# A change to a kernel

A Trainium2 kernel in raw Bass. Each change is traced through the code before it is run; then its result is given, and at the end why.

## The inputs

From the reference program:

~~~python
D_MODEL = 2048
BATCH = 1
SEQ = 512
DEPTH = 1
CHUNK = 64
D_RNN = D_MODEL
LRU_HEADS = 8
LRU_BLOCK = D_RNN // LRU_HEADS
LRU_C = 8.0
CONV_W = 4
D_POOL = D_MODEL // 2
POOL_WINDOWS = (2, 4, 8, 16)
POOL_GROUPS = len(POOL_WINDOWS)
POOL_GW = D_POOL // POOL_GROUPS
N_BRANCH = 2
D_IN = 2 * D_RNN + D_POOL + N_BRANCH * D_MODEL
D_FF = 5632
FFN_CONV_W = 3
N_ADA = 6
EPS = 1e-6
kernel_name = "hybrid_rglru_pool_streaming_trunk"
_drawn_inputs = setup_inputs
def setup_inputs(seed: int = 0) -> dict:
    key = jax.random.key(seed)
    ks = jax.random.split(key, 32)
    L, D = DEPTH, D_MODEL
    f32 = jnp.float32
    def nrm(k, shape, fan_in, mult=1.0):
        return jax.random.normal(k, shape, f32) * (mult * fan_in ** -0.5)
    def small(k, shape, s=0.02):
        return jax.random.normal(k, shape, f32) * s
    u = jax.random.uniform(ks[10], (L, D_RNN), f32, 0.9, 0.999)
    sig = u ** (1.0 / LRU_C)
    lam = jnp.log(sig) - jnp.log1p(-sig)
    return {
        "x": jax.random.normal(ks[0], (BATCH, SEQ, D), f32),
        "c": jax.random.normal(ks[1], (BATCH, D), f32),
        "ada_w": nrm(ks[2], (L, D, N_ADA * D), D, 0.5),
        "ada_b": small(ks[3], (L, N_ADA * D)),
        "norm_mix_g": 1.0 + small(ks[4], (L, D)),
        "w_in": nrm(ks[5], (L, D, D_IN), D),
        "b_in": small(ks[6], (L, D_IN)),
        "conv_w": nrm(ks[7], (L, CONV_W, D_RNN), CONV_W),
        "conv_b": small(ks[8], (L, D_RNN)),
        "lru_wa": nrm(ks[9], (L, LRU_HEADS, LRU_BLOCK, LRU_BLOCK), LRU_BLOCK),
        "lru_ba": small(ks[11], (L, D_RNN)),
        "lru_wx": nrm(ks[12], (L, LRU_HEADS, LRU_BLOCK, LRU_BLOCK), LRU_BLOCK),
        "lru_bx": small(ks[13], (L, D_RNN)),
        "lru_lambda": lam,
        "pool_w": nrm(ks[14], (L, POOL_GROUPS, POOL_GW, POOL_GW), POOL_GW),
        "pool_b": small(ks[15], (L, D_POOL)),
        "pool_scale": 1.0 + small(ks[16], (L, D_POOL), 0.1),
        "proj_a": nrm(ks[17], (L, D_RNN, D), D_RNN),
        "proj_b": nrm(ks[18], (L, D_POOL, D), D_POOL),
        "w_out": nrm(ks[19], (L, D, D), D),
        "norm_ffn_g": 1.0 + small(ks[20], (L, D)),
        "w_up": nrm(ks[21], (L, D, 2 * D_FF), D),
        "ffn_conv_w": nrm(ks[22], (L, FFN_CONV_W, 2 * D_FF), FFN_CONV_W),
        "ffn_conv_b": small(ks[23], (L, 2 * D_FF)),
        "w_down": nrm(ks[24], (L, D_FF, D), D_FF),
        "final_g": 1.0 + small(ks[25], (D,)),
    }
def setup_inputs(seed=0):
    import zlib
    import numpy as np
    out = dict(_drawn_inputs(seed))
    spreads = {}
    factors = {'norm_mix_g': 8.0,
     'b_in': 4.934,
     'conv_b': 4.944,
     'lru_wa': 2.674,
     'lru_ba': 45.294,
     'lru_bx': 21.689,
     'pool_b': 22.136,
     'pool_scale': 3.803,
     'norm_ffn_g': 8.0,
     'ffn_conv_b': 8.0,
     'final_g': 2.718}
    for name, (base, spread) in spreads.items():
        noise = np.random.default_rng([zlib.crc32(name.encode()), seed]).standard_normal(out[name].shape)
        drawn = base * np.exp(spread * noise) if base else spread * noise
        out[name] = jnp.asarray(drawn.astype(out[name].dtype))
    for name, factor in factors.items():
        out[name] = (out[name] * factor).astype(out[name].dtype)
    return out
~~~

## The kernel

This version passes the check below. Parts that the changes do not touch are left out, as marked.

~~~python
import concourse.bass as bass
from concourse import mybir
from contextlib import ExitStack
F32 = mybir.dt.float32
F32R = mybir.dt.float32r
ALU = mybir.AluOpType
ACT = mybir.ActivationFunctionType
P = 128
KB = 1024
QT = 4
UC = 256
EPS = 1e-6
LRU_C = 8.0
WINDOWS = (2, 4, 8, 16)
PAD = 16
RAW, SPLIT = 4, 2
STAGE0 = 7
CHUNK = 2
STAGE = 4
MC = 512
class Steps:
    def __init__(self, sem):
        self.sem, self.n, self.i, self.per = sem, 0, None, 0
    def done(self, instruction):
        self.n += 1
        instruction.then_inc(self.sem, 1)
    def wait(self, engine):
        engine.wait_ge(self.sem, self.n if self.i is None else self.i * self.per + self.n)
    def loop(self, i, per):
        self.i, self.per, self.first = i, per, self.n
    def end(self, turns):
        assert self.n - self.first == self.per, (self.n - self.first, self.per)
        self.n = self.first + self.per * turns
        self.i = None
def trunk_kernel(nc, x, c, ada_w, ada_b, norm_mix_g, w_in, b_in, conv_w, conv_b, lru_wa, lru_ba, lru_wx,
                 lru_bx, lru_lambda, pool_w, pool_b, pool_scale, proj_a, proj_b, w_out, norm_ffn_g, w_up,
                 ffn_conv_w, ffn_conv_b, w_down, final_g, out):
    S, D = x.shape[1], x.shape[2]
    NT = D // P
    ST = S // P
    NQ = NT // QT
    DF = w_down.shape[1]
    GROUPS = DF // P // QT
    HEADS = lru_wa.shape[1]
    TAPS = conv_w.shape[1]
    PAIRS = NT // 2
    PT = pool_b.shape[1] // P
    GT, XP, GA, GB = NT, 2 * NT, 2 * NT + PT, 3 * NT + PT
# ... lines 49 to 51 left out
    U_PW = U_GB0 + NQ
    U_GB1 = U_PW + 2
    U_B = U_GB1 + NQ
    B_SEG = 6
    B_TURNS = 3
    EARLY = 2
    R_BLOCK = EARLY + 2 * B_TURNS
    U_B2 = U_B + 2 * B_SEG * B_TURNS
    U_R = U_B2 + 4
    R_SEG = 9
    R_HEADS = 4
    R_TURNS = HEADS // R_HEADS
    U_M = U_R + R_SEG * HEADS
    U_O = U_M + 8 * PAIRS
    U_F = U_O + 4 * PAIRS
    U_L = U_F + 16
    F_SEG = 24
    U_D = U_L + F_SEG * (GROUPS - 1)
    UNITS = U_D + 8
    TWO = R_TURNS
    def rows(w):
        return w.rearrange("(t p) n -> p t n", p=P)
# ... lines 74 to 80 left out
    resid_spill = nc.dram_tensor("resid_spill", (P, NT, S), F32, kind="Internal").ap()
    pool_spill = nc.dram_tensor("pool_spill", (P, NT, S), F32, kind="Internal").ap()
    def by_tile(v):
        return v.rearrange("a (t p) -> (a t) p", p=P)
    FT = 2 * DF // P
# ... lines 86 to 91 left out
    NP = len(packs)
# ... lines 93 to 103 left out
    with ctx:
        def sem(name):
            return ctx.enter_context(nc.semaphore(name))
        base = -(-nc.sbuf_base // 64) * 64
        top = [0]
        def at(name, shape, dt, offset):
            size = 4
            for n in shape[1:]:
                size *= n
            top[0] = max(top[0], offset + size)
            return nc.alloc_sbuf_tensor_at(name, shape, dt, offset=base + offset)
        TILE = 4 * S
        PAIR = 2 * TILE
# ... lines 117 to 148 left out
        xr = at("xr", [P, 2, S], F32, Z1)
        xr_hi = at("xr_hi", [P, 2, S], F32R, Z1 + PAIR)
        xr_lo = at("xr_lo", [P, 2, S], F32R, Z1 + 2 * PAIR)
# ... lines 152 to 155 left out
        merged = at("merged", [P, NT, S], F32, C)
# ... lines 157 to 160 left out
        W = Z1 + 7 * PAIR
        UNIT = 4 * QT * UC
# ... lines 163 to 165 left out
        K = W + (RAW + 2 * SPLIT) * UNIT
# ... lines 167 to 181 left out
        gate_a = at("gate_a", [P, 2, S], F32, K4 + 4 * MC)
        pb_in = at("pb_in", [P, 2, S], F32, K4 + 4 * MC + PAIR)
        assert base + top[0] <= nc.sbuf_usable_end, (base + top[0], nc.sbuf_usable_end)
        ps = ctx.enter_context(nc.psum_tensor("ps", [P, 8, S], F32))
        def col(name, t, n=1):
            if isinstance(t, int):
                return par[:, place[name] + t:place[name] + t + n]
            return par[:, bass.ds(t + place[name], n)]
        def cols(tensor, t, n=1):
            return tensor[:, t:t + n] if isinstance(t, int) else tensor[:, bass.ds(t, n)]
# ... lines 192 to 207 left out
        gate_ready, pb_made = sem("gate_ready"), sem("pb_made")
# ... lines 209 to 211 left out
        xr_ready, xr_hi_ready, xr_lo_ready = sem("xr_ready"), sem("xr_hi_ready"), sem("xr_lo_ready")
# ... lines 213 to 215 left out
        pb_back, merged_ready, mg_hi, mg_lo = sem("pb_back"), sem("merged_ready"), sem("mg_hi"), sem("mg_lo")
# ... lines 217 to 227 left out
        LATER = GT1 // QT
        CH = NT // CHUNK
        QC = 2 * CH
        SHARE = {b: () if b < 2 else ((0, 1), (6,))[b % 2] for b in range(2 * NQ)}
        def chunk_of(n):
            return n // CH, n % CH, n % CH in SHARE[n // CH]
        def summed(n):
            ours = sum(chunk_of(m)[2] for m in range(n + 1))
            return CHUNK * (n + 1 - ours), ours
        X_BEFORE = {1: 0, 2: 1, 3: 2, 4: 3}
        UNIT_BEFORE = {11: 0, 12: 1, 18: 2, 20: 3}
        SPLIT_FIRST = 13
        SPLIT_AFTER = (9, 13, 17)
        split_due = {QC * (q + 1) + k: 3 * q + 2 + r for q in range(NQ - 1) for r, k in enumerate(SPLIT_AFTER)}
        h_lo_due = {QC * (q + 1) + 1: q for q in range(NQ - 1)}
        B_FEED = (0, 1, 2, 3)
        R_FEED = (0, 1, 2, 4)
        R_SUM = (1, 2, 4, 5)
        EARLY_FEED = ((U_P3, U_P3 + 1, U_P3 + 3, U_GB0), (U_GB0 + 2, U_PW + 1, U_GB1, U_GB1 + 1))
        EARLY_SUM = ((U_P3 + 1, U_P3 + 2, U_GB0, U_GB0 + 1), (U_GB0 + 3, U_GB1, U_GB1 + 1, U_GB1 + 2))
        LRU_UNITS = [U_R + R_SEG * k + 6 for k in range(R_HEADS)]
        assert sorted(u % RAW for u in LRU_UNITS) == list(range(RAW))
        def lru_extra(u):
            return sum(k % RAW == u % RAW and k <= u for k in LRU_UNITS), 1
        def win_of(p):
            return (win_a, win_b)[p % 2]
        def span(start, n):
            return slice(start, start + n) if isinstance(start, int) else bass.ds(start, n)
        block = ctx.enter_context(nc.Block())
        @block.sync
        def _(sp):
            def load(u, src, i=None, n=0, dst=None):
                if i is not None:
                    sp.wait_ge(lo_made, i * n + (u - RAW + 1))
                elif u >= RAW:
                    sp.wait_ge(lo_made, u - RAW + 1)
                sp.dma_start(w_raw[:, u % RAW] if dst is None else dst, src).then_inc(w_loaded[u % RAW], 16)
            def at_reg(v):
                return v if isinstance(v, int) else sp.snap(v)
            def win(tile, q):
                return win_v[:, q * QT:(q + 1) * QT, span(at_reg(tile * P), UC)]
            def ada0(n):
                blk, k = first_blocks[n // CH], n % CH
                if n >= STAGE0:
                    rows_done, shares_done = summed(n - STAGE0)
                    if chunk_of(n - STAGE0)[2]:
                        sp.wait_ge(shared0, shares_done)
                    else:
                        sp.wait_ge(mac0, rows_done)
                sp.dma_start(ada_stage0[:, n % STAGE0], ada_v[:, k * CHUNK:(k + 1) * CHUNK, blk * MC:(blk + 1) * MC]
                             ).then_inc(ada0_in[n % STAGE0], 16)
            def p_unit(u):
                return win(XP + 2 * (u % 3), u // 3) if u < U_P3 else win(XP + 6, u - U_P3)
# ... lines 281 to 313 left out
            def proj_b_unit(j, k):
                return pb_v[:, k * QT:(k + 1) * QT, span(at_reg(j * UC), UC)]
# ... lines 316 to 338 left out
            def out_unit(k, d):
                return wout_v[:, k * QT:(k + 1) * QT, span(at_reg(d * UC), UC)]
# ... lines 341 to 352 left out
            def up(q, g, p):
                return wup_v[:, q * QT:(q + 1) * QT, span(at_reg(g * (QT * P) + ((p // 2) * UC + (p % 2) * DF)), UC)]
            def down(d, g):
                return wdn_v[:, span(at_reg(g * QT), QT), d * UC:(d + 1) * UC]
# ... lines 357 to 390 left out
        def _(pe):
            def products(u, outs, hi, lo, ks=range(QT), start=True, stop=True, slot_of=None, last=True, i=None, n=0,
                         wait=True, tile_ready=None, tile0=0):
                if wait:
                    pe.wait_ge(lo_made, u + 1 if i is None else i * n + (u + 1))
                s = u % SPLIT
                order = [(m, a) for m in range(len(outs)) for a in range(len(ks))]
                if tile_ready is not None:
                    order.sort(key=lambda ma: ma[1])
                for m, a in order:
                        o, k = outs[m], ks[a]
                        if tile_ready is not None and m == 0:
                            pe.wait_ge(tile_ready, tile0 + k + 1)
                        block_of = k if slot_of is None else slot_of[a]
                        wh = w_hi[:, s, block_of, m * P:(m + 1) * P]
                        wl = w_lo[:, s, block_of, m * P:(m + 1) * P]
                        pe.matmul(o, wh, hi(k), start=start and a == 0, stop=False)
                        pe.matmul(o, wh, lo(k), start=False, stop=False)
                        mm = pe.matmul(o, wl, hi(k), start=False, stop=stop and a == len(ks) - 1)
                if last:
                    mm.then_inc(unit_done, 1)
            def banks(b):
                return [ps[:, b], ps[:, b + 1]]
            def tiles(hi, lo, q):
                return (lambda k: hi[:, q * QT + k]), (lambda k: lo[:, q * QT + k])
            def over_model(u, b, hi, lo, i=None, n=0, nq=NQ, qs=None):
                for q in range(nq) if qs is None else qs:
                    products(u + q, banks(b), *tiles(hi, lo, q), start=q == 0, stop=q == nq - 1, i=i, n=n)
            def turn_packs(ns):
                for n in ns:
                    r = pack_rows[n]
                    mm = pe.transpose(ps[:, 4 + n // 4, (n % 4) * P:(n % 4) * P + r], pack_in[0:r, n], ident[0:r, 0:r])
                mm.then_inc(par_turned, 1)
# ... lines 424 to 434 left out
            def spread(bank):
                for s in range(ST):
                    mm = pe.matmul(ps[:, bank, s * P:(s + 1) * P], rstd_wide[:, s], ident[:], start=True, stop=True)
                mm.then_inc(rstd_spread, 1)
            def position_sums(pairs, bank, sem_):
                pe.wait_ge(sq_used, pairs)
                for s in range(ST):
                    mm = pe.matmul(ps[:, bank, s:s + 1], sq_sum[:, s * P:(s + 1) * P], ones[:, 0:1], start=True, stop=True)
                mm.then_inc(sem_, 1)
# ... lines 444 to 456 left out
            def reduce0(b):
                pe.wait_ge(mac0, summed(CH * (b + 1) - 1)[0])
                for m in range(QT):
                    mm = pe.matmul(ps[:, 6 + b % 2, b * QT + m:b * QT + m + 1], ada_acc0[:, b % 2, m * P:(m + 1) * P],
                                   ones[:, 0:1], start=not SHARE[b] and m == 0, stop=m == QT - 1)
                mm.then_inc(reduced0, 1)
            def reduce(seg, bank, i=None, segs=0):
                pe.wait_ge(mac, NT * (seg + 1) if i is None else i * (segs * NT) + NT * (seg + 1))
                for m in range(QT):
                    mm = pe.matmul(ps[:, bank, m:m + 1], ada_acc[:, m * P:(m + 1) * P], ones[:, 0:1], start=True, stop=True)
                mm.then_inc(reduced, 1)
# ... lines 468 to 492 left out
            for g, b in enumerate((2, 4, 6, 0)):
                if g == 3:
                    pe.wait_ge(gate_ready, 1)
                products(U_PW + g // 2, banks(b), (lambda k, g=g: pool_hi[:, 2 * g + k]),
                         (lambda k, g=g: pool_lo[:, 2 * g + k]), ks=range(2), slot_of=[2 * (g % 2), 2 * (g % 2) + 1],
                         last=g % 2 == 1, wait=g % 2 == 0)
            pe.wait_ge(yb_f, 1)
            over_model(U_GB1, 2, col_hi, col_lo)
# ... lines 501 to 510 left out
            with pe.Fori(0, R_TURNS) as i:
                n = R_SEG * R_HEADS
                for head in range(R_HEADS):
                    u, seg = U_R + head * R_SEG, R_BLOCK + head
                    over_model(u, 0, col_hi, col_lo, i, n, qs=(0,))
                    reduce(seg - 1, 4, i, R_HEADS)
                    over_model(u, 0, col_hi, col_lo, i, n, qs=(1, 2, 3))
                    over_model(u + 4, 2, col_hi, col_lo, i, n, qs=(0, 1))
                    pe.wait_ge(xr_lo_ready, i * R_HEADS + (head + 1))
                    for gate in range(2):
                        products(u + 6, banks(4 + 2 * gate), lambda k: xr_hi[:, k], lambda k: xr_lo[:, k], ks=range(2),
                                 slot_of=[2 * gate, 2 * gate + 1], last=gate == 1, wait=gate == 0, i=i, n=n)
                    over_model(u + 5, 2, col_hi, col_lo, i, n, qs=(2, 3))
            pe.wait_ge(gates_ready, HEADS)
            reduce(R_BLOCK + HEADS - 1, 4)
            with pe.Fori(0, PAIRS) as i:
                over_model(U_M, 0, col_hi, col_lo, i, 8)
                over_model(U_M + 4, 2, br_hi, br_lo, i, 8)
# ... lines 529 to 546 left out
            def down(u, d, i=None):
                if d >= 2:
                    base_ = 0 if i is not None else 8 * (GROUPS - 1)
                    pe.wait_ge(down_added, base_ + d - 1 if i is None else i * 8 + (d - 1))
                products(u + d, banks(4 + 2 * (d % 2)), lambda k: u_hi[:, k], lambda k: u_lo[:, k], i=i, n=F_SEG)
# ... lines 552 to 559 left out
            def turn(d):
                pe.wait_ge(scaled_ready, d + 1)
                if d >= 2:
                    pe.wait_ge(rows_ready, d - 1)
                for s in range(ST):
                    for m in range(2):
                        o = ps[:, 2 * (d % 2) + s // 2, (s % 2) * UC + m * P:(s % 2) * UC + (m + 1) * P]
                        mm = pe.transpose(o, scaled[:, d % 2, m, s * P:(s + 1) * P], ident[:])
                mm.then_inc(turned, 1)
# ... lines 569 to 580 left out
        def _(act):
            def split(u, i=None, n=0, extra=0, extra_n=0):
                need = 16 * (u // RAW + 1 + extra)
                act.wait_ge(w_loaded[u % RAW], need if i is None else i * (16 * (n // RAW + extra_n)) + need)
                if u >= SPLIT:
                    act.wait_ge(unit_done, u - 1 if i is None else i * n + (u - 1))
                act.activation(w_hi[:, u % SPLIT], w_raw[:, u % RAW], ACT.Copy).then_inc(hi_made, 1)
            def split_range(us, extra=0):
                for u in us:
                    split(u, extra=extra)
            def feed(seg, quarter, i=None, segs=0):
                for t in range(STAGE * quarter, STAGE * (quarter + 1)):
                    start = (LATER + seg) * MC if i is None else act.snap(i * (segs * MC) + (LATER + seg) * MC)
                    if seg or quarter:
                        done = NT * seg + t - STAGE + 1
                        act.wait_ge(mac, done if i is None else i * (segs * NT) + done)
                    act.dma_start(ada_stage[:, t % STAGE], ada_v[:, t, span(start, MC)]).then_inc(ada_in[t % STAGE], 16)
            def biased(outs, b, func, name, tile, sem_, count=2):
                for m in range(count):
                    a_ = act.activation(outs[m], ps[:, b + m], func, bias=col(name, tile + m), scale=1.0)
                a_.then_inc(sem_, 1)
# ... lines 602 to 606 left out
            for s in range(ST):
# ... lines 608 to 611 left out
                for q in range(NQ):
                    act.wait_ge(x_turned, NQ * s + q + 1)
                    act.activation(xT[:, QT * q:QT * (q + 1), s * P:(s + 1) * P],
                                   ps[:, q].rearrange("p (t c) -> p t c", t=QT), ACT.Copy).then_inc(xT_ready, 1)
            act.wait_ge(rstd_rows, 1)
            act.activation(row_rstd[:], row_rstd[:], ACT.Sqrt).then_inc(std_rows, 1)
            split(0)
            split(1)
            def h_quarter(q):
                act.wait_ge(mod0_ready, 2 * (q + 1))
                act.wait_ge(xn_ready, QT * (q + 1))
                def high(t):
                    act.wait_ge(h_ready, t + 1)
                    act.activation(col_hi[:, t], xn[:, t], ACT.Copy).then_inc(h_hi, 1)
                for t in range(QT * q, QT * (q + 1)):
                    act.activation(xn[:, t], xn[:, t], ACT.Identity, bias=mod[:, SH1 + t:SH1 + t + 1],
                                   scale=small["gain1"][:, t:t + 1]).then_inc(h_ready, 1)
                    if t > QT * q:
                        high(t - 1)
                high(QT * (q + 1) - 1)
# ... lines 632 to 635 left out
            def pool_in(p, b):
                if p == 0:
                    act.wait_ge(pads_ready, 2)
                else:
                    act.wait_ge(pool_f, p)
                biased([z[:, m, PAD:] for m in range(2)], b, ACT.Identity, "b_in", XP + 2 * p, z_ready)
                act.wait_ge(pool_f, p + 1)
                act.activation(pool_hi[:, 2 * p:2 * p + 2], win_of(p)[:, :, PAD:], ACT.Copy).then_inc(pool_hi_ready, 1)
            for p in range(3):
                split(9 + p + 2)
                pool_in(p, 2 * p)
            def position(u, extra=0):
                split(u + 2)
                for seg in range(EARLY):
                    if u in EARLY_FEED[seg]:
                        feed(seg, EARLY_FEED[seg].index(u))
# ... lines 652 to 656 left out
            act.wait_ge(rate_in, 1)
            act.activation(small["sig_l"][:], small["lam_abs"][:], ACT.Sigmoid, scale=-1.0).then_inc(lam_sig, 1)
            biased([gate_b[:, 0, m] for m in range(2)], 0, ACT.Sigmoid, "b_in", GB, gate_ready)
            for k in range(2):
                position(U_PW + k)
                for g in (2 * k, 2 * k + 1):
                    act.wait_ge(yb_f, g + 1)
                    act.activation(yb_hi[:, 2 * g:2 * g + 2], ybf[:], ACT.Copy).then_inc(yb_hi_ready, 1)
            for u in range(U_GB1, U_B):
                position(u)
            biased([gate_b[:, 1, m] for m in range(2)], 2, ACT.Sigmoid, "b_in", GB + 2, gate_ready)
            def store_pb(j, i=None):
                start = 2 * j if i is None else act.snap(i * 4 + 2 * j)
                act.wait_ge(pb_made, j + 1 if i is None else i * 2 + (j + 1))
                act.dma_start(pool_spill[:, span(start, 2)], pbf[:]).then_inc(spilled, 16)
            with act.Fori(0, B_TURNS) as i:
                for half in range(2):
# ... lines 674 to 686 left out
            with act.Fori(0, R_TURNS) as i:
                n = R_SEG * R_HEADS
                for head in range(R_HEADS):
                    seg, tile = R_BLOCK + head, i * (2 * R_HEADS) + 2 * head
                    nth = i * R_HEADS + (head + 1)
                    for k in range(R_SEG):
                        u = U_R + head * R_SEG + k + 2
                        split(u, i, n, *lru_extra(u))
                        if k in R_FEED:
                            feed(seg, R_FEED.index(k), i, R_HEADS)
                        if k == 3:
                            biased([z[:, m, PAD:] for m in range(2)], 0, ACT.Identity, "b_in", tile, z_ready)
                            act.wait_ge(xr_ready, nth)
                            act.activation(xr_hi[:], xr[:], ACT.Copy).then_inc(xr_hi_ready, 1)
                        if k == 6:
                            biased([decay[:, m] for m in range(2)], 4, ACT.Sigmoid, "ba", tile, r_ready)
                            biased([inp[:, m] for m in range(2)], 6, ACT.Sigmoid, "bx", tile, gates_ready)
                            act.wait_ge(gates_ready, nth)
                            for m in range(2):
                                a_ = act.activation(tanh_q[:, m], decay[:, m], ACT.Tanh, scale=cols(small["rate"], tile + m))
                            a_.then_inc(tanh_ready, 1)
                        if k == 7:
                            act.wait_ge(tanh_ready, nth)
                            for m in range(2):
                                a_ = act.activation(decay[:, m], decay[:, m], ACT.Exp, scale=cols(small["neg_rate"], tile + m))
                            a_.then_inc(decay_ready, 1)
                            act.wait_ge(decay_ready, nth)
                            act.activation(z[:, :, PAD:], decay[:], ACT.Square).then_inc(decay_sq, 1)
                        if k == 8:
                            act.wait_ge(var_ready, nth)
                            act.activation(tanh_q[:], tanh_q[:], ACT.Sqrt).then_inc(root_ready, 1)
                            biased([gelu[:, m] for m in range(2)], 2, ACT.Gelu_apprx_tanh, "b_in", tile + GT, gelu_ready)
                            act.wait_ge(ya_f, nth)
                            act.activation(br_hi[:, bass.ds(act.snap(tile), 2)], gelu[:], ACT.Copy).then_inc(ya_hi_ready, 1)
            with act.Fori(0, PAIRS) as i:
                for k in range(8):
                    split(U_M + k + 2, i, 8, TWO)
                    if k == 2:
                        act.dma_start(pb_in[:], pool_spill[:, bass.ds(act.snap(i * 2), 2)]).then_inc(pb_back, 16)
                    if k == 3:
                        biased([gate_a[:, m] for m in range(2)], 0, ACT.Sigmoid, "b_in", i * 2 + GA, gate_ready)
            def merge_hi(d):
                act.wait_ge(merged_ready, d + 1)
                act.activation(col_hi[:, 2 * d:2 * d + 2], merged[:, 2 * d:2 * d + 2], ACT.Copy).then_inc(mg_hi, 1)
            def squares(d, i=None, count=None):
                start = 2 * d if i is None else act.snap(i * 4 + 2 * d)
                act.wait_ge(x2_ready, d + 1 if i is None else i * 2 + (d + 1))
                act.activation(sq[:], resid[:, span(start, 2)], ACT.Square).then_inc(sq_ready, 1)
            merge_hi(0)
            merge_hi(1)
            for k in range(8):
                if k < 3:
                    merge_hi(2 * k + 2)
                    merge_hi(2 * k + 3)
                split(U_O + k + 2, extra=TWO)
                if k % 4 == 3:
                    squares(k // 4)
            with act.Fori(0, 3) as i:
                for half in range(2):
                    for k in range(4):
                        split(U_O + 8 + half * 4 + k + 2, i, 8, TWO)
                        if k == 3:
# ... lines 749 to 751 left out
            def h2_tile(t):
                act.wait_ge(xn2_ready, t + 1)
                act.activation(h2f[:, t % QT], h2f[:, t % QT], ACT.Identity, bias=mod[:, SH2 + t:SH2 + t + 1],
                               scale=small["gain2"][:, t:t + 1]).then_inc(h2_ready, 1)
                act.wait_ge(h2_ready, t + 1)
                act.activation(col_hi[:, t], h2f[:, t % QT], ACT.Copy).then_inc(h2_hi, 1)
            def conv_post(pair, b, nth, i, g4):
                buf = conv_l if pair % 2 else conv_a
                if pair >= 2:
                    act.wait_ge(u_lo_ready if pair % 2 else silu_ready, 1 if i is None else i * 2 + 3)
                for m in range(2):
                    tile = (2 * (pair // 2) + m + (pair % 2) * (DF // P)) + g4
                    a_ = act.activation(buf[:, m], ps[:, b + m], ACT.Identity, bias=col("ffn_b", tile), scale=col("ffn_w2", tile))
                a_.then_inc(tap_ready, 1)
                act.wait_ge(conv_ready, nth)
                if pair % 2 == 0:
                    act.activation(silu_a[:, pair // 2], conv_a[:], ACT.Silu).then_inc(silu_ready, 1)
            def u_high(pair, nth):
                act.wait_ge(uf_ready, nth)
                k = pair // 2
                act.activation(u_hi[:, 2 * k:2 * k + 2], conv_l[:], ACT.Copy).then_inc(u_hi_ready, 1)
            for t in range(QT):
                h2_tile(t)
# ... lines 775 to 791 left out
            def copy_rows(d):
                act.wait_ge(turned, d + 1)
                src = ps[:, 2 * (d % 2):2 * (d % 2) + 2].rearrange("p b (s c) -> p (b s) c", s=2)
                act.activation(rows_out[:, :, d * UC:(d + 1) * UC], src, ACT.Copy).then_inc(rows_ready, 1)
            for d in range(8):
                if U_D + d + 2 < UNITS:
# ... lines 798 to 813 left out
            for s in range(1, ST, 2):
                act.activation(rows_out[:, s], rows_out[:, s], ACT.Copy, scale=row_rstd[:, s:s + 1]).then_inc(rows_act, 1)
        @block.vector
        def _(v):
            own = Steps(steps_v)
            def split(u, i=None, n=0):
                v.wait_ge(hi_made, u + 1 if i is None else i * n + (u + 1))
                v.tensor_tensor(w_lo[:, u % SPLIT], w_raw[:, u % RAW], w_hi[:, u % SPLIT].bitcast(F32), ALU.subtract
                                ).then_inc(lo_made, 1)
            def low(out_, full, high, sem_):
                v.tensor_tensor(out_, full, high.bitcast(F32), ALU.subtract).then_inc(sem_, 1)
            def take_packs(ns, turn):
                v.wait_ge(par_turned, turn)
                for n in ns:
                    last = v.tensor_copy(par[:, n * P:n * P + pack_rows[n]], ps[:, 4 + n // 4, (n % 4) * P:(n % 4) * P + pack_rows[n]])
                last.then_inc(par_ready, 1)
# ... lines 830 to 854 left out
            def mod0(b):
                v.wait_ge(reduced0, b + 1)
                t = first_blocks[b] * QT
                if b % 2 == 0:
                    own.done(v.tensor_tensor(mod[:, t:t + QT], ps[:, 6 + b % 2, b * QT:(b + 1) * QT], col("ada_b", t, QT), ALU.add))
                    own.wait(v)
                    k = t - SC1
                    v.scalar_tensor_tensor(small["gain1"][:, k:k + QT], mod[:, t:t + QT], 1.0, col("g_mix", k, QT),
                                           ALU.add, ALU.mult).then_inc(mod0_ready, 1)
                else:
                    v.tensor_tensor(mod[:, t:t + QT], ps[:, 6 + b % 2, b * QT:(b + 1) * QT], col("ada_b", t, QT), ALU.add
                                    ).then_inc(mod0_ready, 1)
            def widen_rstd():
                own.done(v.reciprocal(row_rstd[:], row_rstd[:]))
                own.wait(v)
                for s in range(ST):
                    last = v.tensor_scalar(rstd_wide[:, s], ones[:], row_rstd[:, s:s + 1], None, ALU.mult)
                last.then_inc(rstd_cast, 1)
            def h_low(q):
                for t in range(QT * q, QT * (q + 1)):
                    v.wait_ge(h_hi, t + 1)
                    low(col_lo[:, t], xn[:, t], col_hi[:, t], h_lo)
# ... lines 877 to 923 left out
            def macs(seg, quarter, i=None, segs=0):
                for t in range(STAGE * quarter, STAGE * (quarter + 1)):
                    need = 16 * (NT // STAGE * seg + quarter + 1)
                    v.wait_ge(ada_in[t % STAGE], need if i is None else i * (16 * (NT // STAGE) * segs) + need)
                    w = ada_stage[:, t % STAGE]
                    if t == 0:
                        v.tensor_scalar(ada_acc[:], w, cact[:, 0:1], None, ALU.mult).then_inc(mac, 1)
                    else:
                        so_far = NT * seg + t
                        v.wait_ge(mac, so_far if i is None else i * (segs * NT) + so_far)
                        v.scalar_tensor_tensor(ada_acc[:], w, cact[:, t:t + 1], ada_acc[:], ALU.mult, ALU.add
                                               ).then_inc(mac, 1)
            def modulation(seg, bank, i=None, segs=0):
                t = (LATER + seg) * QT if i is None else v.snap(i * (segs * QT) + (LATER + seg) * QT)
                tb = (LATER + seg) * QT if i is None else i * (segs * QT) + (LATER + seg) * QT
                v.wait_ge(reduced, seg + 1 if i is None else i * segs + (seg + 1))
                v.tensor_tensor(mod[:, span(t, QT)], ps[:, bank, 0:QT], col("ada_b", tb, QT), ALU.add).then_inc(mod_ready, 1)
            def position(u):
                split(u + 2)
                for seg in range(EARLY):
                    if u in EARLY_SUM[seg]:
                        macs(seg, EARLY_SUM[seg].index(u))
                if u == U_GB0 + 2:
                    modulation(0, 7)
# ... lines 948 to 953 left out
            sm = small
            def step_(ins):
                own.done(ins)
                own.wait(v)
            step_(v.tensor_scalar(sm["lam_neg"][:], col("lam", 0, NT), -1.0, None, ALU.mult))
            v.tensor_tensor(sm["lam_abs"][:], sm["lam_neg"][:], col("lam", 0, NT), ALU.max).then_inc(rate_in, 1)
# ... lines 960 to 974 left out
            for k in range(2):
                position(U_PW + k)
                for g in (2 * k, 2 * k + 1):
                    if g:
                        v.wait_ge(yb_lo_ready, g)
                    for m in range(2):
                        last = v.tensor_scalar(ybf[:, m], ps[:, (2, 4, 6, 0)[g] + m], col("pool_b", 2 * g + m),
                                               col("pool_s", 2 * g + m), ALU.add, ALU.mult)
                    last.then_inc(yb_f, 1)
                    v.wait_ge(yb_hi_ready, g + 1)
                    low(yb_lo[:, 2 * g:2 * g + 2], ybf[:], yb_hi[:, 2 * g:2 * g + 2], yb_lo_ready)
            for u in range(U_GB1, U_B):
                position(u)
            def share_b(j, i=None, b=4):
                v.wait_ge(gate_ready, j + 1 if i is None else i * 2 + (j + 1))
                v.wait_ge(spilled, 16 * (j + 2) if i is None else i * 32 + 16 * (j + 2))
                v.tensor_tensor(pbf[:], ps[:, b:b + 2], gate_b[:, j % 2], ALU.mult).then_inc(pb_made, 1)
            with v.Fori(0, B_TURNS) as i:
                for half in range(2):
# ... lines 994 to 1004 left out
            with v.Fori(0, R_TURNS) as i:
                n = R_SEG * R_HEADS
                own.loop(i, R_HEADS * (TAPS - 1 + 3))
                for head in range(R_HEADS):
                    seg, tile = R_BLOCK + head, i * (2 * R_HEADS) + 2 * head
                    nth = i * R_HEADS + (head + 1)
                    for k in range(R_SEG):
                        split(U_R + head * R_SEG + k + 2, i, n)
                        if k == 1:
                            modulation(seg - 1, 4, i, R_HEADS)
                        if k in R_SUM:
                            macs(seg, R_SUM.index(k), i, R_HEADS)
                        if k == 3:
                            v.wait_ge(z_ready, i * R_HEADS + (head + 1 + len(WINDOWS)))
                            for tap in range(TAPS):
                                w_at = tile + (TAPS - 1 - tap) * NT
                                for m in range(2):
                                    src = z[:, m, PAD - tap:PAD + S - tap]
                                    if tap == 0:
                                        last = v.tensor_scalar(xr[:, m], src, col("conv_w", w_at + m), col("conv_b", tile + m),
                                                               ALU.mult, ALU.add)
                                    else:
                                        last = v.scalar_tensor_tensor(xr[:, m], src, col("conv_w", w_at + m), xr[:, m],
                                                                      ALU.mult, ALU.add)
                                if tap < TAPS - 1:
                                    step_(last)
                            last.then_inc(xr_ready, 1)
                            v.wait_ge(xr_hi_ready, nth)
                            low(xr_lo[:], xr[:], xr_hi[:], xr_lo_ready)
                        if k == 6:
                            v.wait_ge(gates_ready, nth)
                            step_(v.tensor_tensor(inp[:], inp[:], xr[:], ALU.mult))
                        if k == 7:
                            v.wait_ge(decay_sq, nth)
                            v.scalar_tensor_tensor(tanh_q[:], z[:, :, PAD:], 1.0, tanh_q[:], ALU.add, ALU.mult
                                                   ).then_inc(var_ready, 1)
                        if k == 8:
                            v.wait_ge(root_ready, nth)
                            step_(v.tensor_tensor(inp[:], inp[:], tanh_q[:], ALU.mult))
                            for m in range(2):
                                last = v.tensor_tensor_scan(z[:, m, PAD:], decay[:, m], inp[:, m], 0.0, ALU.mult, ALU.add)
                            step_(last)
                            v.wait_ge(gelu_ready, nth)
                            v.tensor_tensor(gelu[:], z[:, :, PAD:], gelu[:], ALU.mult).then_inc(ya_f, 1)
                            v.wait_ge(ya_hi_ready, nth)
                            ts = bass.ds(v.snap(tile), 2)
                            low(br_lo[:, ts], gelu[:], br_hi[:, ts], ya_lo_ready)
                own.end(R_TURNS)
            modulation(R_BLOCK + HEADS - 1, 4)
            v.wait_ge(mod_ready, R_BLOCK + HEADS)
            step_(v.scalar_tensor_tensor(sm["gain2"][:], mod[:, SC2:SC2 + NT], 1.0, col("g_ffn", 0, NT), ALU.add, ALU.mult))
            with v.Fori(0, PAIRS) as i:
                own.loop(i, 1)
                for k in range(8):
                    split(U_M + k + 2, i, 8)
                    if k == 7:
                        v.wait_ge(gate_ready, i + (PAIRS + 1))
                        step_(v.tensor_tensor(gate_a[:], ps[:, 2:4], gate_a[:], ALU.mult))
                        v.wait_ge(pb_back, i * 16 + 16)
                        v.tensor_tensor(merged[:, bass.ds(v.snap(i * 2), 2)], gate_a[:], pb_in[:], ALU.add
                                        ).then_inc(merged_ready, 1)
                own.end(PAIRS)
            def merge_lo(d):
                v.wait_ge(mg_hi, d + 1)
                low(col_lo[:, 2 * d:2 * d + 2], merged[:, 2 * d:2 * d + 2], col_hi[:, 2 * d:2 * d + 2], mg_lo)
            def add_squares(count):
                v.wait_ge(sq_ready, count)
                if not isinstance(count, int) or count > 1:
                    v.wait_ge(sq_used, count - 1)
                step_(v.tensor_tensor(sq_sum[:], sq_sum[:], sq[:, 0], ALU.add))
                v.tensor_tensor(sq_sum[:], sq_sum[:], sq[:, 1], ALU.add).then_inc(sq_used, 1)
            def add_out(d, b, i=None):
                tile = 2 * d if i is None else i * 4 + 2 * d
                for m in range(2):
                    r = resid[:, 2 * d + m] if i is None else resid[:, bass.ds(v.snap(tile + m), 1)].rearrange("p a s -> p (a s)")
                    last = v.scalar_tensor_tensor(r, ps[:, b + m], cols(mod, tile + (GT1 + m)), r, ALU.mult, ALU.add)
                last.then_inc(x2_ready, 1)
                add_squares(d + 1 if i is None else i * 2 + (d + 1))
            merge_lo(0)
            merge_lo(1)
            for k in range(8):
                if k < 3:
                    merge_lo(2 * k + 2)
                    merge_lo(2 * k + 3)
                if k == 3:
                    step_(v.memset(sq_sum[:], 0.0))
                split(U_O + k + 2)
                if k % 4 == 3:
                    v.wait_ge(resid_in[0], 16)
                    add_out(k // 4, 2 * (k // 4))
            for q in range(1, NQ):
                v.wait_ge(resid_in[q], 16)
            with v.Fori(0, 3) as i:
                own.loop(i, 2)
# ... lines 1099 to 1104 left out
            v.wait_ge(sum2, 1)
            v.tensor_scalar(row_rstd[:], ps[:, 4, 0:ST], 1.0 / D, EPS, ALU.mult, ALU.add).then_inc(var2, 1)
            v.wait_ge(std2, 1)
            widen_rstd()
            v.wait_ge(rstd_spread, 2)
            v.tensor_copy(rstd_bc[:], ps[:, 5]).then_inc(rstd_ready, 1)
            v.wait_ge(rstd_ready, 2)
            def xn2(t):
                if t >= QT:
                    v.wait_ge(h2_lo, t - QT + 1)
                v.tensor_tensor(h2f[:, t % QT], resid[:, t], rstd_bc[:], ALU.mult).then_inc(xn2_ready, 1)
            def h2_low(t):
                v.wait_ge(h2_hi, t + 1)
                low(col_lo[:, t], h2f[:, t % QT], col_hi[:, t], h2_lo)
            def conv_taps(pair, b, nth, g4):
                buf = conv_l if pair % 2 else conv_a
                v.wait_ge(tap_ready, nth)
                for tap in (1, 2):
                    for m in range(2):
                        tile = (2 * (pair // 2) + m + (pair % 2) * (DF // P)) + g4
                        last = v.scalar_tensor_tensor(buf[:, m, tap:], ps[:, b + m, 0:S - tap],
                                                      col("ffn_w1" if tap == 1 else "ffn_w0", tile), buf[:, m, tap:],
                                                      ALU.mult, ALU.add)
                    if tap == 1:
                        step_(last)
                last.then_inc(conv_ready, 1)
            def make_u(pair, nth_conv, nth_silu, nth):
                k = pair // 2
                v.wait_ge(conv_ready, nth_conv)
                v.wait_ge(silu_ready, nth_silu)
                v.tensor_tensor(conv_l[:], silu_a[:, k], conv_l[:], ALU.mult).then_inc(uf_ready, 1)
                v.wait_ge(u_hi_ready, nth)
                low(u_lo[:, 2 * k:2 * k + 2], conv_l[:], u_hi[:, 2 * k:2 * k + 2], u_lo_ready)
            def add_down(d, b=None):
                b = 4 + 2 * (d % 2) if b is None else b
                for m in range(2):
                    t = 2 * d + m
                    last = v.scalar_tensor_tensor(resid[:, t], ps[:, b + m], mod[:, GT2 + t:GT2 + t + 1],
                                                  resid[:, t], ALU.mult, ALU.add)
                last.then_inc(down_added, 1)
            xn2(0)
            for t in range(QT):
# ... lines 1147 to 1185 left out
_INS = ['x', 'c', 'ada_w', 'ada_b', 'norm_mix_g', 'w_in', 'b_in', 'conv_w', 'conv_b', 'lru_wa', 'lru_ba', 'lru_wx',
        'lru_bx', 'lru_lambda', 'pool_w', 'pool_b', 'pool_scale', 'proj_a', 'proj_b', 'w_out', 'norm_ffn_g', 'w_up',
        'ffn_conv_w', 'ffn_conv_b', 'w_down', 'final_g']
_OUTS = [((1, 512, 2048), 'float32')]
def kernel(**inputs):
# ... lines 1191 to 1196 left out
    for name in _INS:
        a = _np.ascontiguousarray(inputs[name])
        arrays[f"in_{name}_dram"] = a
        args.append(nc.dram_tensor(f"in_{name}_dram", a.shape, _mybir.dt.from_np(a.dtype), kind="ExternalInput").ap())
    for i, (shape, dtype) in enumerate(_OUTS):
        dt = _mybir.dt.from_np(_np.dtype(dtype))
        args.append(nc.dram_tensor(f"out_{i}_dram", shape, dt, kind="ExternalOutput").ap())
# ... lines 1204 to 1208 left out
~~~

## The check

Each version is built for the chip and then run in the instruction-level simulator with its race detector on. The run must end, and the outputs must be finite and agree with the reference within bounds. A version can fail by a data race, a semaphore race, a deadlock, NaN or inf, wrong values, a read of memory that it has not written, or a refusal by the build. The simulator fills memory that was never written with NaN and refuses most reads of bytes that still belong to an earlier tile.

## Change 1, to the kernel above

~~~diff
--- before.py
+++ after.py
@@ -243,6 +243,7 @@
         B_FEED = (0, 1, 2, 3)
         R_FEED = (0, 1, 2, 4)
         R_SUM = (1, 2, 4, 5)
+        MERGE_AT = {4: (0, 1), 5: (2, 3), 6: (4, 5)}
         EARLY_FEED = ((U_P3, U_P3 + 1, U_P3 + 3, U_GB0), (U_GB0 + 2, U_PW + 1, U_GB1, U_GB1 + 1))
         EARLY_SUM = ((U_P3 + 1, U_P3 + 2, U_GB0, U_GB0 + 1), (U_GB0 + 3, U_GB1, U_GB1 + 1, U_GB1 + 2))
         LRU_UNITS = [U_R + R_SEG * k + 6 for k in range(R_HEADS)]
@@ -516,10 +517,12 @@
                     reduce(seg - 1, 4, i, R_HEADS)
                     over_model(u, 0, col_hi, col_lo, i, n, qs=(1, 2, 3))
                     over_model(u + 4, 2, col_hi, col_lo, i, n, qs=(0, 1))
-                    pe.wait_ge(xr_lo_ready, i * R_HEADS + (head + 1))
-                    for gate in range(2):
-                        products(u + 6, banks(4 + 2 * gate), lambda k: xr_hi[:, k], lambda k: xr_lo[:, k], ks=range(2),
-                                 slot_of=[2 * gate, 2 * gate + 1], last=gate == 1, wait=gate == 0, i=i, n=n)
+                    for t in range(2):
+                        pe.wait_ge(xr_lo_ready, i * (2 * R_HEADS) + (2 * head + t + 1))
+                        for gate in range(2):
+                            products(u + 6, banks(4 + 2 * gate), lambda k: xr_hi[:, k], lambda k: xr_lo[:, k], ks=[t],
+                                     slot_of=[2 * gate + t], start=t == 0, stop=t == 1, last=t == gate == 1,
+                                     wait=t == gate == 0, i=i, n=n)
                     over_model(u + 5, 2, col_hi, col_lo, i, n, qs=(2, 3))
             pe.wait_ge(gates_ready, HEADS)
             reduce(R_BLOCK + HEADS - 1, 4)
@@ -692,12 +695,14 @@
                     for k in range(R_SEG):
                         u = U_R + head * R_SEG + k + 2
                         split(u, i, n, *lru_extra(u))
+                        if k == 4:
+                            for m in range(2):
+                                act.wait_ge(xr_ready, i * (2 * R_HEADS) + (2 * head + m + 1))
+                                act.activation(xr_hi[:, m], xr[:, m], ACT.Copy).then_inc(xr_hi_ready, 1)
                         if k in R_FEED:
                             feed(seg, R_FEED.index(k), i, R_HEADS)
                         if k == 3:
                             biased([z[:, m, PAD:] for m in range(2)], 0, ACT.Identity, "b_in", tile, z_ready)
-                            act.wait_ge(xr_ready, nth)
-                            act.activation(xr_hi[:], xr[:], ACT.Copy).then_inc(xr_hi_ready, 1)
                         if k == 6:
                             biased([decay[:, m] for m in range(2)], 4, ACT.Sigmoid, "ba", tile, r_ready)
                             biased([inp[:, m] for m in range(2)], 6, ACT.Sigmoid, "bx", tile, gates_ready)
@@ -718,27 +723,32 @@
                             biased([gelu[:, m] for m in range(2)], 2, ACT.Gelu_apprx_tanh, "b_in", tile + GT, gelu_ready)
                             act.wait_ge(ya_f, nth)
                             act.activation(br_hi[:, bass.ds(act.snap(tile), 2)], gelu[:], ACT.Copy).then_inc(ya_hi_ready, 1)
-            with act.Fori(0, PAIRS) as i:
-                for k in range(8):
-                    split(U_M + k + 2, i, 8, TWO)
-                    if k == 2:
-                        act.dma_start(pb_in[:], pool_spill[:, bass.ds(act.snap(i * 2), 2)]).then_inc(pb_back, 16)
-                    if k == 3:
-                        biased([gate_a[:, m] for m in range(2)], 0, ACT.Sigmoid, "b_in", i * 2 + GA, gate_ready)
             def merge_hi(d):
                 act.wait_ge(merged_ready, d + 1)
                 act.activation(col_hi[:, 2 * d:2 * d + 2], merged[:, 2 * d:2 * d + 2], ACT.Copy).then_inc(mg_hi, 1)
+            def merge_position(k, i):
+                split(U_M + k + 2, i, 8, TWO)
+                if k == 2:
+                    pair = 2 * i if isinstance(i, int) else act.snap(i * 2)
+                    act.dma_start(pb_in[:], pool_spill[:, span(pair, 2)]).then_inc(pb_back, 16)
+                if k == 3:
+                    biased([gate_a[:, m] for m in range(2)], 0, ACT.Sigmoid, "b_in", i * 2 + GA, gate_ready)
+            with act.Fori(0, PAIRS - 1) as i:
+                for k in range(8):
+                    merge_position(k, i)
+            for k in range(8):
+                merge_position(k, PAIRS - 1)
+                for d in MERGE_AT.get(k, ()):
+                    merge_hi(d)
             def squares(d, i=None, count=None):
                 start = 2 * d if i is None else act.snap(i * 4 + 2 * d)
                 act.wait_ge(x2_ready, d + 1 if i is None else i * 2 + (d + 1))
                 act.activation(sq[:], resid[:, span(start, 2)], ACT.Square).then_inc(sq_ready, 1)
-            merge_hi(0)
-            merge_hi(1)
+            merge_hi(PAIRS - 2)
             for k in range(8):
-                if k < 3:
-                    merge_hi(2 * k + 2)
-                    merge_hi(2 * k + 3)
                 split(U_O + k + 2, extra=TWO)
+                if k == 0:
+                    merge_hi(PAIRS - 1)
                 if k % 4 == 3:
                     squares(k // 4)
             with act.Fori(0, 3) as i:
@@ -1012,6 +1022,10 @@
                         split(U_R + head * R_SEG + k + 2, i, n)
                         if k == 1:
                             modulation(seg - 1, 4, i, R_HEADS)
+                        if k == 4:
+                            for m in range(2):
+                                v.wait_ge(xr_hi_ready, i * (2 * R_HEADS) + (2 * head + m + 1))
+                                low(xr_lo[:, m], xr[:, m], xr_hi[:, m], xr_lo_ready)
                         if k in R_SUM:
                             macs(seg, R_SUM.index(k), i, R_HEADS)
                         if k == 3:
@@ -1026,11 +1040,10 @@
                                     else:
                                         last = v.scalar_tensor_tensor(xr[:, m], src, col("conv_w", w_at + m), xr[:, m],
                                                                       ALU.mult, ALU.add)
+                                    if tap == TAPS - 1:
+                                        last.then_inc(xr_ready, 1)
                                 if tap < TAPS - 1:
                                     step_(last)
-                            last.then_inc(xr_ready, 1)
-                            v.wait_ge(xr_hi_ready, nth)
-                            low(xr_lo[:], xr[:], xr_hi[:], xr_lo_ready)
                         if k == 6:
                             v.wait_ge(gates_ready, nth)
                             step_(v.tensor_tensor(inp[:], inp[:], xr[:], ALU.mult))
@@ -1053,20 +1066,26 @@
             modulation(R_BLOCK + HEADS - 1, 4)
             v.wait_ge(mod_ready, R_BLOCK + HEADS)
             step_(v.scalar_tensor_tensor(sm["gain2"][:], mod[:, SC2:SC2 + NT], 1.0, col("g_ffn", 0, NT), ALU.add, ALU.mult))
-            with v.Fori(0, PAIRS) as i:
-                own.loop(i, 1)
-                for k in range(8):
-                    split(U_M + k + 2, i, 8)
-                    if k == 7:
-                        v.wait_ge(gate_ready, i + (PAIRS + 1))
-                        step_(v.tensor_tensor(gate_a[:], ps[:, 2:4], gate_a[:], ALU.mult))
-                        v.wait_ge(pb_back, i * 16 + 16)
-                        v.tensor_tensor(merged[:, bass.ds(v.snap(i * 2), 2)], gate_a[:], pb_in[:], ALU.add
-                                        ).then_inc(merged_ready, 1)
-                own.end(PAIRS)
+            def merge_position(k, i):
+                split(U_M + k + 2, i, 8)
+                if k == 7:
+                    v.wait_ge(gate_ready, i + (PAIRS + 1))
+                    step_(v.tensor_tensor(gate_a[:], ps[:, 2:4], gate_a[:], ALU.mult))
+                    v.wait_ge(pb_back, i * 16 + 16)
+                    pair = 2 * i if isinstance(i, int) else v.snap(i * 2)
+                    v.tensor_tensor(merged[:, span(pair, 2)], gate_a[:], pb_in[:], ALU.add).then_inc(merged_ready, 1)
             def merge_lo(d):
                 v.wait_ge(mg_hi, d + 1)
                 low(col_lo[:, 2 * d:2 * d + 2], merged[:, 2 * d:2 * d + 2], col_hi[:, 2 * d:2 * d + 2], mg_lo)
+            with v.Fori(0, PAIRS - 1) as i:
+                own.loop(i, 1)
+                for k in range(8):
+                    merge_position(k, i)
+                own.end(PAIRS - 1)
+            for k in range(8):
+                merge_position(k, PAIRS - 1)
+                for d in MERGE_AT.get(k, ()):
+                    merge_lo(d)
             def add_squares(count):
                 v.wait_ge(sq_ready, count)
                 if not isinstance(count, int) or count > 1:
@@ -1080,15 +1099,13 @@
                     last = v.scalar_tensor_tensor(r, ps[:, b + m], cols(mod, tile + (GT1 + m)), r, ALU.mult, ALU.add)
                 last.then_inc(x2_ready, 1)
                 add_squares(d + 1 if i is None else i * 2 + (d + 1))
-            merge_lo(0)
-            merge_lo(1)
+            merge_lo(PAIRS - 2)
             for k in range(8):
-                if k < 3:
-                    merge_lo(2 * k + 2)
-                    merge_lo(2 * k + 3)
                 if k == 3:
                     step_(v.memset(sq_sum[:], 0.0))
                 split(U_O + k + 2)
+                if k == 0:
+                    merge_lo(PAIRS - 1)
                 if k % 4 == 3:
                     v.wait_ge(resid_in[0], 16)
                     add_out(k // 4, 2 * (k // 4))
~~~

### Trace

1. The hunks, in diff order.
   - New table `MERGE_AT = {4: (0, 1), 5: (2, 3), 6: (4, 5)}`.
   - PE, LRU loop: the gate products now run tile-outer, gate-inner, with a wait on `xr_lo_ready` per tile; banks 4..7.
   - ACT, LRU loop: the `xr_hi` copy moves from k=3 to k=4, split in two, ahead of `feed`.
   - ACT, merge: `Fori(0, PAIRS)` becomes PAIRS-1 turns plus an unrolled pair 7; `merge_hi(0..5)` goes inside it at k=4..6, 6 after it, 7 after the first U_O split.
   - DVE, LRU loop: `xr_lo` moves to k=4 in two halves; `xr_ready` is incremented per m at the last tap.
   - DVE, merge and output phase: the mirror of ACT for `merge_lo`, `merged`, `gate_a`, `own`.

2. Counts of the three xr semaphores. NT=16, HEADS=8, R_HEADS=4, R_TURNS=2. Each head gives two increments of `xr_ready` (tap 3, m=0 and m=1), two of `xr_hi_ready` and two of `xr_lo_ready`. The waits are `i * (2 * R_HEADS) + (2 * head + m + 1)`: head 0 of turn 0 waits 1, 2; head 3 waits 7, 8; turn 1 head 0 waits 9, 10; the last head waits 15, 16. The totals are 16. Each has a single incrementing engine. The old `nth` waits on these three are removed, and none remains in the printed lines.

3. Does the half copy read finished data? `last.then_inc(xr_ready, 1)` at tap 3 sits inside the m loop, so count 1 covers `xr[:, 0]` and count 2 covers `xr[:, 1]`. Tap 2 is followed by `step_(last)`, so tap 3's accumulation reads are ordered. `own` still takes 3 tap steps, one at k=6 and two at k=8: 6 per head, 24 per turn, equal to `R_HEADS * (TAPS - 1 + 3)`.

4. Can moving the copy to k=4 form a cycle? Take head unit u.
   - ACT at k=4 does `split` of u+6, which waits for unit u+4 complete.
   - PE runs u+4 and u+5 before its first `xr_lo_ready` wait, and u+5 was split at k=3, so u+4 finishes.
   - The LRU unit's load waits `lo_made` through u+2, which is long past.
   - DVE at k=4 splits u+6, then waits `xr_hi_ready`, which ACT supplies before `feed`.
   - `feed(seg, 3)` at k=4 has t=12..15 and waits 9..12 products of the segment, which are quarter 2. DVE makes these in `macs` at k=4, after the low halves.

   With the copy placed after `feed`, ACT would wait for macs and DVE for the copy. The diff places it before `if k in R_FEED`, which closes that cycle.

5. Write-after-read on `xr`, `xr_hi`, `xr_lo` between heads. The next head's `xr_hi` write follows a split that waits for its own unit 4, after PE's previous gate unit. `xr_lo` follows DVE's split, whose `hi_made` wait comes after that same PE count. DVE rewrites `xr` at the next k=3, having already waited for both high copies; its own k=6 read of `xr` is followed by `step_`. `z` is overwritten by Square at k=7, after ACT has met both `xr_ready` counts, so the tap reads are done.

6. PE accumulation. For t=0: `start=True`, `stop=False`, slot 2*gate; for t=1: `start=False`, slot 2*gate+1. `ks=[t]` gives a=0, so `start and a == 0` fires once per output bank, at t=0. Does gate interleaving let one start clear another group? Outputs are banks 4,5 and 6,7, one S=512 fp32 tile per bank, and the Trainium skill's PSUM page confines the clear to the bank written. Four groups in four banks are independent. `t == gate == 0` waits once, `t == gate == 1` increments `unit_done` once, on the last matmul issued. The lambdas take k=t, matching the old tile-to-block pairing. Bank 4's earlier modulation value is read by DVE at k=1 before the k=4 low halves, so that read is ordered too.

7. The early overwrite of `col_hi` in pair 7. PE reads `col_hi`/`col_lo` in units 0..3 of the pair and `br_hi` in 4..7. ACT at k=4 runs split of U_M+6 with i=7: it waits `unit_done` at 56 + U_M + 5, so units 0..4 of pair 7 are complete. All column reads are past. Only then come `merge_hi(0)`, `merge_hi(1)`. DVE writes `col_lo` only after `mg_hi`, so it inherits that ordering. Had the first merge been at k=2, unit 3 could still be reading, but tiles 12..15, not the tiles 0..3 that `merge_hi(0)` and `merge_hi(1)` write.

8. Are the merged inputs there? After seven DVE turns `merged_ready` reaches 7. `merge_hi(5)` needs 6, `merge_hi(6)` needs 7. `merge_hi(7)` needs 8, incremented by DVE at k=7 of the unrolled pair. That needs unit 7 complete, `gate_ready` 16 and `pb_back` 128. Does DVE's read of banks 2:4 imply unit 7 done? It follows split(U_M+9), whose high half waits `unit_done` through U_M+7. Yes. ACT reaches that split without waiting on a later DVE result; it issues `merge_hi(6)` and the U_O+2 split before `merge_hi(7)`. The U_O+2 split needs U_O's unit done.

9. Does that last point deadlock? Unit U_O reads tiles 0..3, so it needs at most `mg_lo` 2, already made at k=4, and its weights were split at pair 7's k=6. PE can finish it without `merge_hi(7)`. The exact PE waits are in left-out lines; the previous version also had the U_O+2 split after merges 2 and 3 only, with merges 4 to 7 later, so PE's wait for unit 0 could not exceed 4. Six low merges precede this split now. DVE reaches `merge_lo(6)` and its U_O+2 split in the same order. `merge_hi(7)` comes after ACT's k=0 split, and DVE's after its own k=0 split, before the unit reading tiles 12..15.

10. PSUM reuse after early `mg_lo`. Previously any `mg_lo` count followed DVE's final read of banks 2:4; now counts 1..6 may precede it. Could PE overwrite bank 2 early? `add_out(k // 4, 2 * (k // 4))` puts output pair 0 in banks 0,1 over units 0..3. Banks 2,3 begin with unit 4, after unit 3, whose tiles 12..15 need `merge_lo(7)`; that follows the read in DVE order and the `merged_ready` → `mg_hi` chain. Banks 0,1 were last read by ACT's gate at k=3, before ACT split U_O at k=6, and PE needs that split.

11. Plain-integer calls. With i=7, `span(14, 2)` is a slice, `col` gets ints, and waits get ints; `w_loaded` need is `7 * 32 + need`, the value of the loop's eighth turn. `own.loop(i, 1)` with `own.end(PAIRS - 1)` advances n by 7; the unrolled `step_` then adds 1 with `i` None. The slots stay aligned since 8 is a multiple of RAW and SPLIT. No new buffers appear.

12. What stays unseen: PE's output-phase waits and sync's residual reload. A hidden wait on `mg_hi` or `mg_lo` used as a mark for the end of the merge loop would be weakened. No printed line shows one.

13. The riskiest new access is `merge_hi(0)` overwriting `col_hi` inside pair 7. It is closed by `act.wait_ge(unit_done, ...)` in the k=4 split. The cycle risk at k=4 of the LRU loop closes by placement before `feed`. No fault was found; the forecast is a pass.

Verdict before the run: it passes the check (chance of passing: 88 in 100).

### Result

The version passed the check.

## Why change 1 passed

A near version deadlocked:

~~~text
DeadlockException: Deadlock detected!
simulate(): machine quiescent with 6 timeline(s) still parked — deadlock:
  Core 0: DVE waits for ACT, ACT waits for DVE.
  The program has branches, so an instruction said to be still to come may never run.
  Core 0: DVE is stuck at I-9290 (TensorTensor, kernel.py:834): xr_hi_ready (Sem165) is 0 and must be >= 1. ACT I-6565 (Activation, kernel.py:705) would add 1, but comes 12 instructions after I-11095, where ACT is stuck; 7 more instructions would add to it.
[cut]
~~~

From that version to this one:

~~~diff
--- before.py
+++ after.py
@@ -696,12 +696,12 @@
                         u = U_R + head * R_SEG + k + 2
                         split(u, i, n, *lru_extra(u))
+                        if k == 4:
+                            for m in range(2):
+                                act.wait_ge(xr_ready, i * (2 * R_HEADS) + (2 * head + m + 1))
+                                act.activation(xr_hi[:, m], xr[:, m], ACT.Copy).then_inc(xr_hi_ready, 1)
                         if k in R_FEED:
                             feed(seg, R_FEED.index(k), i, R_HEADS)
                         if k == 3:
                             biased([z[:, m, PAD:] for m in range(2)], 0, ACT.Identity, "b_in", tile, z_ready)
-                        if k == 4:
-                            for m in range(2):
-                                act.wait_ge(xr_ready, i * (2 * R_HEADS) + (2 * head + m + 1))
-                                act.activation(xr_hi[:, m], xr[:, m], ACT.Copy).then_inc(xr_hi_ready, 1)
                         if k == 6:
                             biased([decay[:, m] for m in range(2)], 4, ACT.Sigmoid, "ba", tile, r_ready)
~~~

The most fragile place is k=4 of the LRU loop. On DVE, `v.wait_ge(xr_hi_ready, ...)` and the two `low` calls precede `macs(seg, 2)`. On ACT, `feed(seg, 3)` covers t=12..15, and its `act.wait_ge(mac, ...)` needs products 9..12 of the segment. For head 0 of turn 0, seg is 8, so the values are 137..140. Those products are exactly the ones `macs(seg, 2)` makes.

The passing version keeps the `if k == 4:` copy before `if k in R_FEED:`. ACT then needs only `xr_ready`, which DVE raised at k=3, and DVE is released to make the products.

The near version had the copy after `feed`. Its message reports DVE at `xr_hi_ready` 0, needing 1, with ACT stuck 12 instructions before the activation that would add 1. ACT's stuck instruction is not named by type; it is likely the first `mac` wait of `feed(seg, 3)`. The "7 more instructions" match the rest of 2 × 4 copies in the loop body, and the value 0 places the stop at the first head. The deciding rule comes from the code: each engine's program meets its waits in order, and here each wait's producer stood behind the other's wait.

For the merge, the k=4 split waits `unit_done` for units 0..4 of pair 7 before `col_hi` is overwritten.

The trace in hindsight. The forecast was right. Step 4 decided it: it named the cycle that the near version's run shows, and the placement that closes it. Step 7 closed the `col_hi` overwrite.

Step 9 is false at "Six low merges precede this split now": DVE issues `merge_lo(0)` to `merge_lo(5)` in pair 7 and then `merge_lo(PAIRS - 2)`, so seven precede `split(U_O + 2)`. The conclusion is unaffected.

Step 9 leaned on the unseen PE waits, and step 10 on the unseen order in which PE fills banks 0..3 in the output phase. Step 12 admitted the PE waits and the residual reload. The pass settles these doubts for the simulator only; a chip was not run.

To carry over. When a cross-engine handshake is moved to another position of an interleaved schedule, list every wait on both engines at that position in program order, and check that no two of these waits each have their producer standing behind the other. Here a prefetch's buffer-reuse wait was enough to close the cycle.
